# A change to a kernel

A Trainium2 kernel in raw Bass. Each change is traced through the code before it is run; then its result is given, and at the end why.

## The inputs

From the reference program:

~~~python
D_MODEL = 1024
BATCH = 1
SEQ = 512
DEPTH = 1
HEAD_DIM = 64
NSA_HEADS = 8
NSA_KV_GROUPS = 2
SWA_HEADS = 8
SWA_KV_GROUPS = 2
FOX_HEADS = 8
MIX_WIDTH = 8 * HEAD_DIM
N_BRANCH = 3
Q_BLOCK = 128
CMP_LEN = 32
CMP_STRIDE = 16
CMP_HIDDEN = 256
SLC_LEN = 64
SLC_TOPK = 8
NSA_WINDOW = 256
SWA_WINDOW = 128
N_BUCKETS = 32
MAX_DISTANCE = 128
D_FF = 256 * ((8 * D_MODEL // 3 + 255) // 256)
CONV_WIDTH = 3
RMS_EPS = 1e-6
NEG_INF = -1e30
FORCE_SCORE = 1e9
N_QK_GAINS = 6
KV_A = NSA_KV_GROUPS * HEAD_DIM
KV_B = SWA_KV_GROUPS * HEAD_DIM
IN_SPLITS = (
    ('a_q', NSA_HEADS * HEAD_DIM), ('a_kc', KV_A), ('a_vc', KV_A), ('a_ks', KV_A), ('a_vs', KV_A),
    ('a_kw', KV_A), ('a_vw', KV_A), ('a_gate', NSA_HEADS * 3),
    ('b_q', SWA_HEADS * HEAD_DIM), ('b_k', KV_B), ('b_v', KV_B),
    ('c_q', FOX_HEADS * HEAD_DIM), ('c_k', FOX_HEADS * HEAD_DIM), ('c_v', FOX_HEADS * HEAD_DIM),
    ('c_f', FOX_HEADS),
    ('merge', N_BRANCH * D_MODEL),
)
DEPTH_2 = 2
def setup_inputs(seed=0):
    out = dict(first_inputs(seed))
    for name, value in second_inputs(seed + 1).items():
        if name != "x":
            out[name + "_2"] = value
    return out
def setup_inputs(seed=0):
    import zlib
    import numpy as np
    out = dict(_drawn_inputs(seed))
    spreads = {}
    factors = {'qk_gain': 2.922,
     'sinks': 7.727,
     'conv_b': 3.78,
     'b_ada_2': 2.752,
     'q_scale_2': 8.0,
     'k_scale_2': 8.0,
     'sgu_ln_g_2': 25.069,
     'sgu_ln_b_2': 25.059,
     'b_spatial_2': 25.528,
     'w_branch_a_2': 3.224}
    for name, (base, spread) in spreads.items():
        noise = np.random.default_rng([zlib.crc32(name.encode()), seed]).standard_normal(out[name].shape)
        drawn = base * np.exp(spread * noise) if base else spread * noise
        out[name] = jnp.asarray(drawn.astype(out[name].dtype))
    for name, factor in factors.items():
        out[name] = (out[name] * factor).astype(out[name].dtype)
    return out
~~~

## The kernel

This version passes the check below. Parts that the changes do not touch are left out, as marked.

~~~python
from contextlib import ExitStack
import numpy as np
import concourse.bass as bass
from concourse import mybir
F32 = mybir.dt.float32
R32 = mybir.dt.float32r
ACT = mybir.ActivationFunctionType
ALU = mybir.AluOpType
AX = mybir.AxisListType
P = 128
T = 512
TT = T // P
D = 1024
DK = D // P
HD = 64
H = 8
# ... lines 17 to 20 left out
FH = FT // 2
N_CMP = 31
CMP_HID = 256
L_TAB = 384
LAYERS = 2
# ... lines 26 to 30 left out
SMALL = 4 * DK + 2
# ... lines 32 to 42 left out
    block = ((p // HD) == (c // HD)).astype(np.float32)
# ... lines 44 to 75 left out
    before = (np.arange(P)[:, None] < np.arange(P)[None, :]).astype(np.float32)
    count = np.broadcast_to(np.arange((T // P + 1) * P, dtype=np.float32), (P, (T // P + 1) * P))
# ... lines 78 to 93 left out
    def __init__(self, sem, eng):
        self.sem, self.n, self.eng = sem, 0, eng
# ... lines 96 to 100 left out
    def __init__(self, nc, dram):
        self.nc, self.dram, self.previous, self.stages = nc, dram, None, 0
    def sb(self, ctx, name, shape, dtype=F32):
        return ctx.enter_context(self.nc.sbuf_tensor(f"{name}_{self.stages}", shape, dtype))
# ... lines 105 to 113 left out
    def __init__(self, prog, names, pool_dma):
        self.prog, self.names, self.pool_dma = prog, names + pool_dma, pool_dma
# ... lines 116 to 120 left out
        self.block = nc.Block()
        block = self.block.__enter__()
        before = self.prog.previous
        if before is not None and before.sems:
            @block.sync
            def _(sp):
                for name, sem in zip(before.names, before.sems):
                    if name not in before.pool_dma:
                        sp.sem_clear(sem)
        if before is not None and before.pool_dma:
            @block.gpsimd
            def _(pool):
                for name, sem in zip(before.names, before.sems):
                    if name in before.pool_dma:
                        pool.dma_reset(range(sem.num, sem.num + 1))
                        pool.sem_clear(sem)
# ... lines 137 to 144 left out
    def __init__(self, prog, ctx, chunks, slots, size):
        self.nc, self.chunks, self.slots = prog.nc, chunks, slots
        self.mem = prog.sb(ctx, "weights", [P, slots, size])
        self.loaded = [ctx.enter_context(prog.nc.semaphore(f"weights_loaded_{i}")) for i in range(slots)]
        self.used = ctx.enter_context(prog.nc.semaphore("weights_used"))
        self.plan()
# ... lines 151 to 155 left out
        for c, parts in enumerate(chunks):
            total[c % self.slots] += 16 * len(parts)
            self.need.append(total[c % self.slots])
    def slot(self, c, k, n, at=0):
# ... lines 160 to 169 left out
    def clear(self, sp):
        for sem in self.loaded + [self.used]:
            sp.sem_clear(sem)
# ... lines 173 to 175 left out
    def __init__(self, prog, ctx, ring, pieces):
        self.ring, self.pieces = ring, pieces
        self.hi = prog.sb(ctx, "pieces_hi", [P, self.BUFFERS, 4, P], R32)
        self.lo = prog.sb(ctx, "pieces_lo", [P, self.BUFFERS, 4, P], R32)
# ... lines 180 to 204 left out
class Modulation:
    def __init__(self, prog, ctx, cond, first, end, buffers):
        self.buffers = buffers
        self.prog, self.cond, self.first, self.end = prog, cond, first, end
# ... lines 209 to 211 left out
        self.bank = prog.ps(ctx, "ada_sums", [P, 4 * (end - first)])
        self.loaded = [ctx.enter_context(prog.nc.semaphore(f"ada_loaded_{first}_{i}")) for i in range(self.buffers)]
        self.row = ctx.enter_context(prog.nc.semaphore(f"ada_row_{first}"))
        self.summed = ctx.enter_context(prog.nc.semaphore(f"ada_summed_{first}"))
# ... lines 216 to 251 left out
        cols = slice(4 * self.first, 4 * self.end)
        with prog.stage("biased") as (block, s):
            @block.tensor
            def _(pe):
                self.sum_columns(pe, self.all_rows)
# ... lines 257 to 268 left out
            def _(sp):
                for sem in self.loaded + [self.row, self.summed]:
                    sp.sem_clear(sem)
# ... lines 272 to 276 left out
        def _(act):
            for k in range(src.shape[1]):
                act.copy(hi[:, k, :], src[:, k, :]).then_inc(s["hi_ready"], 1)
        @block.vector
        def _(dve):
            for k in range(src.shape[1]):
                dve.wait_ge(s["hi_ready"], k + 1)
                dve.tensor_tensor(lo[:, k, :], src[:, k, :], hi[:, k, :].bitcast(F32), ALU.subtract)
def rows(w, k=DK):
    return w.rearrange("(k p) n -> p k n", p=P)
def vectors(prog, ring, groups, also=()):
# ... lines 288 to 290 left out
        bank = prog.ps(ctx, "lines_turned", [P, len(groups), P])
# ... lines 292 to 304 left out
            def _(pe):
                pe.wait_ge(s["loaded"], 16 * sum(len(views) for dst, views in groups))
                for i, (dst, views) in enumerate(groups):
                    n = dst.shape[-1]
                    last = pe.transpose(bank[:, i, 0:n], lines[0:n, i, :], prog.ident[0:n, 0:n])
                last.then_inc(s["turned"], 1)
            @block.vector
            def _(dve):
                dve.wait_ge(s["turned"], 1)
                for i, (dst, views) in enumerate(groups):
                    dve.tensor_copy(dst, bank[:, i, 0:dst.shape[-1]])
def as_rows(view):
    return view.rearrange("(k p) -> k p", p=P)
ALL, LEFT, RIGHT = slice(0, P), slice(0, HD), slice(HD, P)
# ... lines 319 to 336 left out
            def _(pe):
                for k in range(DK):
                    pe.wait_ge(s["squared"], k + 1)
                    pe.matmul(total[:, :], prog.ones[:, :], sq[:, k % 2, :], start=(k == 0),
                              stop=(k == DK - 1)).then_inc(s["summed"], 1)
# ... lines 342 to 354 left out
        gather = prog.gather
# ... lines 356 to 394 left out
def transpose_tiles(prog, jobs, pieces=1):
    nc = prog.nc
    with ExitStack() as ctx:
        banks = prog.ps(ctx, "turned", [P, 4, T])
# ... lines 399 to 411 left out
            def _(dve):
                for j in range(0, len(jobs), 2):
                    dve.wait_ge(s["turned"], j + 1)
                    dve.tensor_copy(jobs[j][1], bank(j)).then_inc(s["emptied_dve"], 1)
            @block.scalar
            def _(act):
                for j in range(1, len(jobs), 2):
                    act.wait_ge(s["turned"], j + 1)
                    act.copy(jobs[j][1], bank(j)).then_inc(s["emptied_act"], 1)
# ... lines 421 to 424 left out
        banks = prog.ps(ctx, "products", [P, 4, T])
        pieces = []
        for j, (chunk, w, parts) in enumerate(tiles):
# ... lines 428 to 432 left out
            def _(sp):
                ring.run_ahead(sp, end)
# ... lines 435 to 610 left out
        at, listed = 0, []
# ... lines 612 to 633 left out
    for part in range(2):
# ... lines 635 to 642 left out
    chunks, at = first_chunks(d)
# ... lines 644 to 658 left out
            prog.gather = prog.sb(heads, "gather", [P, NORM_W])
# ... lines 660 to 663 left out
                def _(sp):
                    for t in range(TT):
                        sp.dma_start(x_tok[:, t, :], d["x"][0, t * P:(t + 1) * P, :]).then_inc(s["loaded"], 16)
                    sp.dma_start(prog.gather[:, :], d["cst_norm"]).then_inc(s["loaded"], 16)
                    sp.wait_ge(s["loaded"], 16 * TT + 16)
                @block.gpsimd
                def _(pool):
                    pool.memset(prog.zeros[:, :], 0.0)
# ... lines 672 to 695 left out
                def _(act):
                    act.activation(cond, cond, ACT.Silu)
# ... lines 698 to 725 left out
            def _(sp):
                ring.clear(sp)
# ... lines 728 to 781 left out
    parts = []
# ... lines 783 to 822 left out
            def _(act):
                act.activation(w_tok[:, :, P:P + 3 * H], w_tok[:, :, P:P + 3 * H], ACT.Sigmoid)
# ... lines 825 to 828 left out
            def _(act):
                act.copy(near[:, :, P:3 * P], tables[:, :, T - 2 * P:T])
            @block.vector
            def _(dve):
                dve.tensor_tensor(near[:, :, 0:P], tables[:, :, T - 3 * P:T - 2 * P],
                                  prog.window.unsqueeze(1).to_broadcast([P, H, P]), ALU.add)
                for h in range(H):
                    g = w_tok[:, 0, P + 3 * h:P + 3 * h + 1]
                    dve.tensor_scalar(factors[:, h:h + 1], g, prog.seen, None, ALU.mult)
# ... lines 838 to 873 left out
        banks = prog.ps(ctx, "hidden", [P, 4, T])
# ... lines 875 to 877 left out
            def _(sp):
                for which in range(2):
                    sp.dma_start(w2[:, which, :, :], rows(d["cmp_w2"][0, which], 2)).then_inc(s["loaded"], 16)
                ring.run_ahead(sp, at["cmp_w1"] + 2)
# ... lines 882 to 923 left out
            def _(act):
                for j in range(4):
                    act.wait_ge(s["hidden_ready"], j + 1)
                    act.activation(hid[:, j // 2, j % 2, :], banks[:, j, 0:2 * N_CMP],
                                   ACT.Gelu_apprx_tanh).then_inc(s["gelu_ready"], 1)
# ... lines 929 to 940 left out
            def _(sp):
                sp.dma_start(sinks[:, 0, :], d["sinks"].to_broadcast([P, H])).then_inc(s["loaded"], 16)
            @block.vector
            def _(dve):
                dve.wait_ge(s["loaded"], 16)
                dve.tensor_scalar(sinks[:, 1, :], sinks[:, 0, :], -1.0, None, ALU.mult)
# ... lines 947 to 992 left out
                def _(sp):
                    sp.dma_start(fb[:, :], d["forget_bias"].rearrange("a h -> h a")).then_inc(s["loaded"], 16)
# ... lines 995 to 1003 left out
                def _(pool):
                    pool.memset(right[:, :, :], 0.0).then_inc(s["ones_ready"], 1)
                    pool.memset(left[:, :], 0.0).then_inc(s["ones_ready"], 1)
# ... lines 1007 to 1037 left out
def merge_branches(prog, ring, c0, h, oT, y, n_branch, ada=None):
# ... lines 1039 to 1060 left out
            def _(sp):
                ring.run_ahead(sp, c0 + n)
# ... lines 1063 to 1153 left out
def residual_product(prog, ring, c0, y, xT, factor=None, ada=None):
    nc = prog.nc
    with ExitStack() as ctx:
        banks = prog.ps(ctx, "banks", [P, 4, T])
# ... lines 1158 to 1164 left out
            def _(sp):
                ring.run_ahead(sp, c0 + 2)
# ... lines 1167 to 1176 left out
            def _(act):
                for i in range(2 * DK):
                    if ada and i % 2 == 0:
                        ada.load(act, ADA_B + ADA_C * (i // 2 - 1))
                    split.round(act, s, i)
# ... lines 1182 to 1221 left out
                def _(sp):
                    ring.run_ahead(sp, c0 + (FH + 1) // 2)
# ... lines 1224 to 1312 left out
                def _(sp):
                    ring.run_ahead(sp, c1 + DK // 2)
# ... lines 1315 to 1323 left out
                def _(act):
                    for i in range(n * DK):
                        if i % n == 0:
                            ada.load(act, ada_down + ADA_D * (i // n - 1))
                        split.round(act, s, i)
# ... lines 1329 to 1344 left out
EXPERTS, TOP, GROUPS, TOP_GROUPS = 64, 8, 8, 4
# ... lines 1346 to 1358 left out
        at, listed = 0, []
# ... lines 1360 to 1378 left out
class Experts:
    WHOLE, FIRST, SECOND = range(3)
    def __init__(self, prog, ctx, l):
        d = prog.dram
        self.l = l
        self.mem = prog.sb(ctx, "experts", [P, 3, EXPERT])
        self.up_loaded = [ctx.enter_context(prog.nc.semaphore(f"up_loaded_{i}")) for i in range(3)]
        self.down_loaded = [ctx.enter_context(prog.nc.semaphore(f"down_loaded_{i}")) for i in range(3)]
        self.shared = [d["ws_gate_2"][l], d["ws_up_2"][l], d["ws_down_2"][l]]
        self.routed = [d["w_gate_2"], d["w_up_2"], d["w_down_2"]]
    def up(self, slot):
        return self.mem[:, slot, 0:4 * DK * P].rearrange("p (h k n) -> p h k n", h=2, k=DK)
    def down(self, slot):
        return self.mem[:, slot, 4 * DK * P:6 * DK * P].rearrange("p (k n) -> p k n", k=2)
    def first_loads(self, sp, plan):
        es = [sp.value_load(plan[0:1, at:at + 1], min_val=0, max_val=EXPERTS - 1) for at in (0, P, P + 1)]
# ... lines 1395 to 1404 left out
                     self.routed[2][self.l, e].rearrange("(p k) n -> p (k n)", p=P)).then_inc(self.down_loaded[slot], 16)
# ... lines 1406 to 1411 stand in the diff
        sq = prog.sb(ctx, "squares", [P, 2, T])
# ... lines 1413 to 1416 left out
        with prog.stage("total_ready", "mean_ready", "centred", "squared", "summed", "root_ready",
# ... lines 1418 to 1428 left out
            def _(act):
# ... lines 1430 to 1435 left out
                act.activation(root[:, :], total[:, 1, :], ACT.Sqrt, bias=prog.ln_eps[:, 0:1],
                               scale=1.0 / D).then_inc(s["root_ready"], 1)
# ... lines 1438 to 1467 left out
        banks = prog.ps(ctx, "products", [P, 4, T])
# ... lines 1469 to 1506 left out
            def _(pool):
                pool.memset(prog.zeros[:, :], 0.0)
# ... lines 1509 to 1706 left out
def spatial_gating(prog, l, v, oT):
    nc, d = prog.nc, prog.dram
    with ExitStack() as ctx:
# ... lines 1710 to 1717 left out
        banks = prog.ps(ctx, "mixed", [P, 2, T])
        with prog.stage("loaded", "turned", "w_ready", "wide_ready", "b_ready", "mixed_ready", "step") as (block, s):
            @block.sync
            def _(sp):
                sp.dma_start(w_s[:, :, :], d["w_spatial_2"][l].rearrange("g i j -> i g j")).then_inc(s["loaded"], 16)
                sp.dma_start(b_s[:, :], d["b_spatial_2"][l]).then_inc(s["loaded"], 16)
                sp.dma_start(pairs[:, :], d["cst_pairs"]).then_inc(s["loaded"], 16)
# ... lines 1725 to 1746 left out
            def _(act):
                for j in range(2):
                    act.wait_ge(s["turned"], j + 1)
                    act.copy(w_sT[:, 4 * j:4 * j + 4, :].rearrange("p g i -> p (g i)"), turned[:, j, :]).then_inc(s["w_ready"], 1)
            @block.vector
            def _(dve):
# ... lines 1753 to 1756 left out
                for m in range(4):
                    dve.wait_ge(s["mixed_ready"], m + 1)
                    for_each = b_wide[:, m:m + 1, :].to_broadcast([P, TT, P])
# ... lines 1760 to 1775 stand in the diff
        rstd = prog.sb(ctx, "rstd", [P, TT, 2])
        score = prog.sb(ctx, "score", [P, TT, EXPERTS])
        left = prog.sb(ctx, "left_over", [P, TT, EXPERTS])
# ... lines 1779 to 1785 left out
        halves, wholes, odd, odd_from, last_seat = [
            prog.sb(ctx, name, [P, EXPERTS]) for name in ("halves", "wholes", "odd", "odd_from", "last_seat")]
# ... lines 1788 to 1792 left out
        found = prog.sb(ctx, "found", [P, 2, 2, 2])
        cols = prog.sb(ctx, "cols", [P, 20])
# ... lines 1795 to 1797 left out
        before, index = prog.before, prog.index
        banks = prog.ps(ctx, "banks", [P, 8, T])
        router_ps = banks[:, 2:2 + TT, 0:EXPERTS]
        count_ps = banks[:, 2, 0:EXPERTS]
        place_ps = banks[:, 3, 0:TT * EXPERTS].rearrange("p (t e) -> p t e", t=TT)
        plan_ps = banks[:, 0, :].rearrange("p (i n) -> p i n", i=4)
        shared_ps = [[banks[:, 6 - 2 * m + j, :] for m in range(2)] for j in range(2)]
# ... lines 1805 to 1811 stand in the diff
                    sp.dma_start(shared_up[:, j, :, :], rows(experts.shared[j])).then_inc(s["shared_loaded"], 16)
                sp.dma_start(shared_down[:, :, :], rows(experts.shared[2], 2)).then_inc(shared_down_loaded, 16)
                sp.wait_ge(s["h_copied"], 2 * TT)
                sp.dma_start(d["tokens"].rearrange("(t p) n -> p t n", p=P), h_tok[:, :, :]).then_inc(s["stored"], 16)
                sp.wait_ge(s["plan_ready"], 1)
                experts.first_loads(sp, plan)
                sp.wait_ge(s["stored"], 16)
            @block.tensor
            def _(pe):
# ... lines 1821 to 1839 left out
                def turn_h(i):
# ... lines 1841 to 1845 left out
                    for m in range(4):
# ... lines 1847 to 1854 stand in the diff
                for t in range(TT):
# ... lines 1856 to 1875 left out
                pe.wait_ge(s["shared_loaded"], 32)
                shared_product(0, 0)
                shared_product(1, 0)
                pe.wait_ge(s["cols_ready"], 1)
                pe.wait_ge(s["h_copied"], 2 * TT)
# ... lines 1881 to 1887 stand in the diff
                act.wait_ge(s["moments_ready"], TT)
                act.activation(root[:, :], moments[:, :, 1], ACT.Sqrt, bias=prog.ln_eps[:, 0:1]).then_inc(s["root_ready"], 1)
                act.wait_ge(s["offset_ready"], 1)
                for t in range(TT):
                    act.activation(rows_hat[:, t, 0:512], banks[:, 2 * t, :], ACT.Identity, bias=rstd[:, t, 1:2],
# ... lines 1893 to 1909 left out
            def _(dve):
# ... lines 1911 to 1974 left out
                dve.sem_inc(s["chosen"], 1)
                one = prog.ones[:, 0:EXPERTS]
                def scalar(out, in0, a, op, b=None, op2=None):
                    link(dve.tensor_scalar(out, in0, a, b, op) if op2 is None else dve.tensor_scalar(out, in0, a, b, op, op2))
                def tensors(out, in0, in1, op):
                    link(dve.tensor_tensor(out, in0, in1, op))
# ... lines 1981 to 1994 left out
                link(dve.scalar_tensor_tensor(out=odd[:, :], in0=wholes[:, :], scalar=-2.0, in1=halves[:, :],
# ... lines 1996 to 1998 left out
                link(dve.tensor_tensor_scan(wholes_to, one, wholes[:, :], 0.0, ALU.mult, ALU.add))
# ... lines 2000 to 2006 stand in the diff
                tensors(four, three, n_wholes, ALU.add)
# ... lines 2008 to 2023 stand in the diff
                dve.wait_ge(s["early"], 2)
                tensors(more[:, :, :, :], to[:, :, :].unsqueeze(2).to_broadcast(quad),
                        x4[:, :, :].unsqueeze(3).to_broadcast(quad), ALU.is_le)
                link(dve.tensor_reduce(experts_at, more[:, :, :, :], AX.X, ALU.add))
                tensors(fewer[:, :, :], odd_from[:, :].unsqueeze(1).to_broadcast(pair),
# ... lines 2029 to 2050 left out
                dve.sem_inc(s["cols_ready"], 1)
                dve.wait_ge(s["counted"], 2)
                link(dve.scalar_tensor_tensor(out=seat[:, :, :], in0=place_ps, scalar=1.0, in1=sel[:, :, :],
                                              op0=ALU.add, op1=ALU.mult))
                dve.wait_ge(s["plan_turned"], 1)
                link(dve.tensor_copy(plan[:, 0:2 * P].rearrange("p (i n) -> p i n", i=2), plan_ps[0:1, 0:4:2, :]))
# ... lines 2057 to 2078 stand in the diff
        hidT = prog.sb(ctx, "hid_turned", [P, 2, FF])
        y = prog.sb(ctx, "y_seats", [P, 2, D])
        find_ps = prog.ps(ctx, "find_ps", [P, T])
        turn_ps = prog.ps(ctx, "turn_ps", [P, 2, T])
# ... lines 2083 to 2094 stand in the diff
            def end_of(eng):
                return eng.value_load(plan[0:1, 2 * P:2 * P + 1], min_val=15, max_val=31)
            def past(j, n):
                return not isinstance(j, int) or j >= n
            def all_waited(eng, sems, n):
                for sem in sems:
                    eng.wait_ge(sem, n)
            def experts_of(eng, r, b):
                return [eng.value_load(plan[0:1, bass.ds(at, 1)], min_val=0, max_val=EXPERTS - 1)
                        for at in ((r,) if b == 0 else (P + 2 * r, P + 2 * r + 1))]
            @block.sync
            def _(sp):
                def load_up(r, b):
                    es = experts_of(sp, r, b)
# ... lines 2109 to 2112 left out
                def load_down(r, b):
                    es = experts_of(sp, r, b)
# ... lines 2115 to 2128 left out
                load_down(end, 1)
            @block.gpsimd
# ... lines 2131 to 2147 stand in the diff
                    pool.sem_inc(s["go"], 1)
# ... lines 2149 to 2159 stand in the diff
                def both(r):
                    gather(r + 1, 0)
                    scatter(r - 1, 1)
                    gather(r + 1, 1)
# ... lines 2164 to 2168 left out
                for b in range(2):
                    pool.wait_ge(scattered[b], 16 * end + 16)
                    pool.wait_ge(gathered[b], 16 * end + 32)
            @block.tensor
            def _(pe):
                def find(r, b):
                    j = 2 * r + b
                    es = experts_of(pe, r, b) if b == 0 else []
# ... lines 2177 to 2191 stand in the diff
                    if past(j, 1):
                        pe.wait_ge(s["copied_dve"], j)
# ... lines 2194 to 2198 left out
                def up(r, b):
                    j = 2 * r + b
                    for i in range(b + 1):
                        pe.wait_ge(experts.up_loaded[b + i], 32 * (r + 1))
# ... lines 2203 to 2220 left out
                def down(r, b):
                    j = 2 * r + b
                    for i in range(b + 1):
                        pe.wait_ge(experts.down_loaded[b + i], 16 * (r + 1))
                    pe.wait_ge(s["hid_copied"], j + 1)
                    for side in range(2):
                        if past(j, 1):
                            pe.wait_ge(s["y_dve"] if side == 0 else s["y_act"], j)
                        for k in range(2):
                            for i, part in enumerate((ALL,) if b == 0 else halves):
                                made = pe.matmul(y_ps[part, side, :], hidT[:, b, k * P + part.start:k * P + part.stop],
                                                 experts.down(b + i)[:, k, side * 512:(side + 1) * 512],
# ... lines 2233 to 2244 stand in the diff
                up(0, 1)
# ... lines 2246 to 2264 left out
            def _(act):
# ... lines 2266 to 2283 left out
                def weigh(r, b):
# ... lines 2285 to 2289 left out
                    act.activation(y[:, b, 512:1024], y_ps[:, 1, :], ACT.Copy,
                                   scale=share[:, bass.ds(j, 1)]).then_inc(s["y_act"], 1)
# ... lines 2292 to 2314 left out
            def _(dve):
                def match(r, b):
                    j = 2 * r + b
# ... lines 2318 to 2346 stand in the diff
                    if past(r, 1):
# ... lines 2348 to 2359 left out
                def weigh(r, b):
                    j = 2 * r + b
                    dve.wait_ge(s["noted"], j + 1)
                    if past(j, 2):
                        dve.wait_ge(scattered[b], 16 * r)
                    dve.tensor_scalar(write_at[:, b:b + 1], note[:, bass.ds(j, 1), 0], float(T * TOP), None,
                                      ALU.add).then_inc(s["write_noted"], 1)
                    dve.tensor_tensor(share[:, bass.ds(j, 1)], note[:, bass.ds(j, 1), 1], note[:, bass.ds(j, 1), 2],
                                      ALU.add).then_inc(s["shared_out"], 1)
                    all_waited(dve, down_made[b], 2 * r + 1)
# ... lines 2370 to 2381 stand in the diff
                product(0, 0)
                copy(0, 1)
                match(2, 0)
                keep(1, 1)
# ... lines 2386 to 2404 left out
def combine(prog, shared_down, hid, shared_loaded, xT, factor):
# ... lines 2406 to 2408 left out
    with ExitStack() as ctx:
        rows_sb = prog.sb(ctx, "rows_sb", [P, 2 * TT, half_r, D])
        banks = prog.ps(ctx, "turned_sum", [P, DK, T])
        with prog.stage(*[f"loaded_{j}" for j in range(2 * TT)], "halved", "paired", "turned") as (block, s):
            @block.sync
            def _(sp):
                for j in range(2 * TT):
                    t, part = j // 2, j % 2
                    sp.dma_start(rows_sb[:, j, :, :],
                                 results[t, :, part * half_r:(part + 1) * half_r, :]).then_inc(s[f"loaded_{j}"], 16)
            @block.tensor
            def _(pe):
# ... lines 2421 to 2425 left out
                for j in range(2 * TT):
                    t, part = j // 2, j % 2
                    cols = slice(t * P, (t + 1) * P)
# ... lines 2429 to 2447 left out
def second_block(prog, xT, all_mod, late):
    nc, d = prog.nc, prog.dram
    with ExitStack() as ctx:
        router = prog.sb(ctx, "router", [P, LAYERS, DK, EXPERTS])
        rb = prog.sb(ctx, "router_bias", [P, LAYERS, EXPERTS])
        lists = prog.sb(ctx, "lists", [P, sum(LISTS)])
        prog.before, prog.count, prog.index, prog.limits, prog.steps, prog.behind, prog.absent, prog.turns = [
            lists[:, sum(LISTS[0:i]):sum(LISTS[0:i + 1])] for i in range(len(LISTS))]
# ... lines 2456 to 2459 left out
        for l in range(LAYERS):
            mod = all_mod[:, 6 * DK * l:6 * DK * (l + 1)]
            small = late[:, 32 + l * SMALL:32 + (l + 1) * SMALL]
            norms = small[:, 0:4 * DK].rearrange("p (i k) -> p i k", i=4)
# ... lines 2464 to 2470 left out
                    prog.gather = prog.sb(heads, "gather", [P, SELECT_2])
# ... lines 2472 to 2486 left out
                    def _(sp):
                        ring.clear(sp)
            with ExitStack() as summed, ExitStack() as moe:
                shared_down = prog.sb(summed, "shared_down", [P, 2, D])
                hid = prog.sb(summed, "hid_shared", [P, 2, T])
                shared_loaded = summed.enter_context(nc.semaphore("shared_down_loaded"))
                experts = Experts(prog, moe, l)
                sel = prog.sb(moe, "chosen", [P, TT, EXPERTS])
                seat = prog.sb(moe, "seat", [P, TT, EXPERTS])
# ... lines 2496 to 2508 stand in the diff
                    @block.sync
                    def _(sp):
                        sp.sem_clear(shared_loaded)
            layer_norm(prog, xT, norms[:, 2, :], norms[:, 3, :])
def store(prog, xT, out):
    nc = prog.nc
    with ExitStack() as ctx:
# ... lines 2516 to 2518 left out
        with prog.stage("stored") as (block, s):
            @block.sync
            def _(sp):
                for t in range(TT):
                    sp.dma_start(out[0, t * P:(t + 1) * P, :], x_tok[:, t, :]).then_inc(s["stored"], 16)
                sp.wait_ge(s["stored"], 16 * TT)
def build(nc, dram, out):
    prog = Program(nc, dram)
    dram["scratch"] = nc.dram_tensor("scratch", [H, P * L_TAB], F32, kind="Internal").ap()
    dram["tokens"] = nc.dram_tensor("tokens", [T, D], F32, kind="Internal").ap()
    dram["results"] = nc.dram_tensor("results", [T * TOP, D], F32, kind="Internal").ap()
    with ExitStack() as ctx:
        square = prog.sb(ctx, "square", [P, CST_W])
        prog.ones = prog.sb(ctx, "ones", [P, P])
        prog.eps = prog.sb(ctx, "eps", [P, 1])
        prog.ln_eps = prog.sb(ctx, "ln_eps", [P, 1])
        prog.ident = square[:, IDENT:IDENT + P]
        prog.block_ones = square[:, BLOCK:BLOCK + P]
        prog.window = square[:, WIN:WIN + P]
        prog.causal = square[:, CAUSAL:CAUSAL + T]
        prog.seen = square[:, SEEN:SEEN + 1]
        prog.fox = square[:, FOXSEL:FOXSEL + H]
        xT = prog.sb(ctx, "xT", [P, DK, T])
        with prog.stage("loaded") as (block, s):
            @block.sync
            def _(sp):
                sp.dma_start(square[:, :], dram["cst_square"]).then_inc(s["loaded"], 16)
                sp.wait_ge(s["loaded"], 16)
            @block.gpsimd
            def _(pool):
                pool.memset(prog.ones[:, :], 1.0)
                pool.memset(prog.eps[:, :], RMS_EPS)
                pool.memset(prog.ln_eps[:, :], LN_EPS)
        mod = prog.sb(ctx, "all_mod", [P, 6 * DK * LAYERS])
        late = prog.sb(ctx, "late", [P, 32 + LAYERS * SMALL])
# ... lines 2554 to 2562 left out
def kernel(**inputs):
# ... lines 2564 to 2566 left out
    arrays, dram = {}, {}
# ... lines 2568 to 2571 left out
        dram[name] = nc.dram_tensor(f"in_{name}_dram", a.shape, mybir.dt.from_np(a.dtype), kind="ExternalInput").ap()
# ... lines 2573 to 2575 left out
~~~

## The check

Each version is built for the chip and then run in the instruction-level simulator with its race detector on. The run must end, and the outputs must be finite and agree with the reference within bounds. A version can fail by a data race, a semaphore race, a deadlock, NaN or inf, wrong values, a read of memory that it has not written, or a refusal by the build. The simulator fills memory that was never written with NaN and refuses most reads of bytes that still belong to an earlier tile. The race detector takes semaphore waits and drains, with what follows from them, as order. Queue order serves between TensorE's matmuls and transposes, except in the row-tile case below; on another engine it does not order a compute instruction's write after an earlier compute instruction's read, whatever the distance. It also counts as data races, when nothing orders them, two engines on one PSUM bank and 32-partition quadrant, reads included; two matmuls from different row tiles of one tiling mode into one bank and quadrant; and two Pool instructions in which different Q7 cores both read or both write the same 16 partitions, the cores being counted from each operand's start partition. A wait on an engine's compute instruction covers its earlier compute instructions. Most reads of SBUF or PSUM bytes last written under another tensor's name are refused, padding included.

## Change 1, to the kernel above

~~~diff
--- before.py
+++ after.py
@@ -1406,6 +1406,55 @@
     def clear(self, sp):
         for sem in self.up_loaded + self.down_loaded:
             sp.sem_clear(sem)
+class Passes:
+    def __init__(self, prog, ctx):
+        nc = prog.nc
+        self.halves = (LEFT, RIGHT)
+        self.seats = prog.sb(ctx, "seats", [P, 2, TT, P], R32)
+        self.picked = prog.sb(ctx, "picked", [P, TT, 2, 4], R32)
+        self.note = prog.sb(ctx, "note", [P, P, 3])
+        self.read_at = ctx.enter_context(nc.sbuf_tensor(f"read_at_{prog.stages}", [P, 2], mybir.dt.uint32))
+        self.x = prog.sb(ctx, "x_seats", [P, 2, D])
+        self.gathered = [ctx.enter_context(nc.semaphore(f"gathered_{b}")) for b in range(2)]
+    def parts(self, b):
+        return (ALL,) if b == 0 else self.halves
+    def select(self, prog, dve, b, es, firsts, seat, info):
+        if b == 1:
+            for i, e in enumerate(es):
+                dve.tensor_copy(self.picked[:, :, i:i + 1, :], info[:, :, bass.ds(e, 1), :])
+        for t in range(TT):
+            for i, e in enumerate(es):
+                part = self.parts(b)[i]
+                last = dve.tensor_scalar(self.seats[:, b, t, part], prog.count[:, 0:part.stop - part.start], firsts[i],
+                                         seat[:, t, bass.ds(e, 1)], ALU.add, ALU.is_equal)
+        return last
+    def find(self, pe, b, e, info, out):
+        for t in range(TT):
+            if b == 0:
+                last = pe.matmul(out[:, 0:4], self.seats[:, b, t, :], info[:, t, bass.ds(e, 1), :], start=(t == 0),
+                                 stop=(t == TT - 1))
+            else:
+                last = pe.matmul(out[:, 0:8], self.seats[:, b, t, :],
+                                 self.picked[:, t, :, :].rearrange("p i n -> p (i n)"), start=(t == 0),
+                                 stop=(t == TT - 1))
+        return last
+    def keep_reads(self, dve, b, out):
+        for i, part in enumerate(self.parts(b)):
+            last = dve.tensor_scalar(self.read_at[part, b:b + 1], out[part, 4 * i:4 * i + 1], float(T), None, ALU.add)
+        return last
+    def keep_notes(self, dve, b, j, out):
+        for i, part in enumerate(self.parts(b)):
+            last = dve.tensor_copy(self.note[part, bass.ds(j, 1), :].rearrange("p a n -> p (a n)"),
+                                   out[part, 4 * i + 1:4 * i + 4])
+        return last
+    def gather(self, prog, pool, b, last_token):
+        return pool.indirect_dma_start(self.x[:, b, :], None, prog.dram["tokens"],
+                                       bass.IndirectOffsetOnAxis(ap=self.read_at[:, b:b + 1], axis=0),
+                                       bounds_check=last_token, oob_is_err=False)
+    def clear(self, pool):
+        for sem in self.gathered:
+            pool.dma_reset(range(sem.num, sem.num + 1))
+            pool.sem_clear(sem)
 def layer_norm(prog, xT, gain, shift):
     nc = prog.nc
     with ExitStack() as ctx:
@@ -1760,16 +1809,16 @@
                     link(dve.tensor_tensor(work[:, m % 2, :].rearrange("p (t i) -> p t i", t=TT),
                                            banks[:, m % 2, :].rearrange("p (t i) -> p t i", t=TT), for_each, ALU.add))
                     link(dve.tensor_tensor(oT[:, m, :], oT[:, m, :], work[:, m % 2, :], ALU.mult))
-def route_tokens(prog, experts, late_norms, mod, xT, rw, rb, shared_down, shared_down_loaded,
+def route_tokens(prog, experts, passes, late_norms, mod, xT, rw, rb, shared_down, shared_down_loaded,
                  hid, sel, seat, info, plan, base):
     nc, d = prog.nc, prog.dram
     gain, shift = late_norms[:, 0, :], late_norms[:, 1, :]
     with ExitStack() as ctx:
         hT = prog.sb(ctx, "hT_e", [P, DK, T])
-        h_tok = prog.sb(ctx, "h_tok", [P, TT, D])
         shared_up = prog.sb(ctx, "shared_up", [P, 2, DK, FF])
+        rows_hat = prog.sb(ctx, "rows_hat", [P, TT, D])
+        h_tok = rows_hat
         by_turns = h_tok[:, :, :].rearrange("p t (k a) -> p t a k", k=DK)
-        rows_hat = prog.sb(ctx, "rows_hat", [P, TT, D])
         stats = prog.sb(ctx, "stats", [P, TT, 2, 6])
         moments = prog.sb(ctx, "moments", [P, TT, 2])
         root = prog.sb(ctx, "root", [P, TT])
@@ -1805,7 +1854,22 @@
         with prog.stage("shared_loaded", "folded", "rows_turned", "stats_ready", "moments_ready", "root_ready", "rstd_ready",
                         "offset_ready", "normalised_act", "normalised_dve", "early", "back_made", "x_made", "h_made", "made", "scored", "step", "h_turned",
                         "h_copied", "stored", "gate_made", "up_made", "silu_ready", "chosen", "counted", "cols_ready",
-                        "plan_turned", "plan_ready") as (block, s):
+                        "plan_turned", "plan_ready", "cleared", "matched", "found", "noted",
+                        "read_noted", "go") as (block, s):
+            find_ps = [banks[:, 1, 16 * b:16 * b + 8] for b in range(2)]
+            def experts_of(eng, b):
+                return [eng.value_load(plan[0:1, at:at + 1], min_val=0, max_val=EXPERTS - 1)
+                        for at in ((0,) if b == 0 else (P, P + 1))]
+            @block.gpsimd
+            def _(pool):
+                pool.memset(passes.x[:, :, :], 0.0).then_inc(s["cleared"], 1)
+                last_token = pool.to_reg(T - 1)
+                pool.wait_ge(s["cleared"], 1)
+                pool.wait_ge(s["stored"], 16)
+                for b in range(2):
+                    pool.wait_ge(s["read_noted"], b + 1)
+                    pool.sem_inc(s["go"], 1)
+                    passes.gather(prog, pool, b, last_token).then_inc(passes.gathered[b], 16)
             @block.sync
             def _(sp):
                 for j in range(2):
@@ -1847,8 +1911,13 @@
                         last = pe.transpose(banks[:, i % 2, m * P:(m + 1) * P], hT[:, 4 * j + m, t * P:(t + 1) * P],
                                             prog.ident[:, :])
                     last.then_inc(s["h_turned"], 1)
-                def shared_product(j, m):
+                def shared_product(j, m, hook=False):
                     for k in range(DK):
+                        if hook and k == 5:
+                            pe.wait_ge(s["plan_ready"], 1)
+                            e = experts_of(pe, 0)[0]
+                            pe.wait_ge(s["matched"], 1)
+                            passes.find(pe, 0, e, info, find_ps[0]).then_inc(s["found"], 1)
                         last = pe.matmul(shared_ps[j][m], shared_up[:, j, k, m * P:(m + 1) * P], hT[:, k, :],
                                          start=(k == 0), stop=(k == DK - 1))
                     last.then_inc(s["up_made"] if j else s["gate_made"], 1)
@@ -1881,7 +1950,9 @@
                 for i in range(4):
                     last = pe.matmul(plan_ps[:, i, :], wide[:, i, :], prog.ident[:, :], start=True, stop=True)
                 last.then_inc(s["plan_turned"], 1)
-                shared_product(0, 1)
+                shared_product(0, 1, hook=True)
+                pe.wait_ge(s["matched"], 2)
+                passes.find(pe, 1, None, info, find_ps[1]).then_inc(s["found"], 1)
                 shared_product(1, 1)
             @block.scalar
             def _(act):
@@ -2000,7 +2071,7 @@
                 tensors(odd_from[:, :], odd_to, odd[:, :], ALU.subtract)
                 scalar(last_seat[:, :], halves[:, :], -1.0, ALU.add, float(SEATS), ALU.mult)
                 n_odd, n_wholes = to[:, 0, EXPERTS - 1:EXPERTS], to[:, 1, EXPERTS - 1:EXPERTS]
-                four, three, passes, left_over, late, past_odd, gap, lacking = [
+                four, three, n_rounds, left_over, late, past_odd, gap, lacking = [
                     cols[:, i:i + 1] for i in (0, 1, 2, 3, 4, 5, 6, 7)]
                 by_either, firsts, ranges, starts = cols[:, 8:10], cols[:, 10:12], cols[:, 12:14], cols[:, 14:16]
                 tensors(three, n_wholes, n_odd, ALU.add)
@@ -2008,16 +2079,16 @@
                 tensors(less[:, :, :], prog.steps.rearrange("p (a b) -> p a b", a=2),
                         cols[:, 0:2].unsqueeze(2).to_broadcast([P, 2, 32]), ALU.is_lt)
                 link(dve.tensor_reduce(by_either, less[:, :, :], AX.X, ALU.add))
-                tensors(passes, cols[:, 8:9], cols[:, 9:10], ALU.max)
+                tensors(n_rounds, cols[:, 8:9], cols[:, 9:10], ALU.max)
                 scalar(plan[:, 2 * P:2 * P + 1], cols[0:1, 2:3], -1.0, ALU.add)
-                scalar(left_over, n_wholes, passes, ALU.subtract, 0.0, ALU.max)
+                scalar(left_over, n_wholes, n_rounds, ALU.subtract, 0.0, ALU.max)
                 xo, xw = x4[:, 0, 0:1], x4[:, 1, 1:2]
                 tensors(xo, three, prog.behind, ALU.add)
                 tensors(past_odd, index, n_odd, ALU.subtract)
                 tensors(late, past_odd, left_over, ALU.is_ge)
                 link(dve.scalar_tensor_tensor(out=gap, in0=late, scalar=left_over, in1=past_odd, op0=ALU.mult,
                                               op1=ALU.subtract))
-                tensors(xw, passes, gap, ALU.subtract)
+                tensors(xw, n_rounds, gap, ALU.subtract)
                 tensors(firsts, index.to_broadcast([P, 2]), to[:, :, EXPERTS - 1], ALU.is_lt)
                 pair, quad = [P, 2, EXPERTS], [P, 2, 2, EXPERTS]
                 experts_at, seats_at = found[:, 0, :, :], found[:, 1, :, :]
@@ -2057,22 +2128,27 @@
                 dve.sem_inc(s["plan_ready"], 1)
                 link(dve.tensor_copy(base[:, :, :], plan_ps[:, 1:4:2, :]))
                 scalar(seat[:, :, :], seat[:, :, :], -1.0, ALU.add)
+                one_of, two_of = experts_of(dve, 0), experts_of(dve, 1)
+                passes.select(prog, dve, 0, one_of, [base[:, 0, 0:1]], seat, info)
                 link(dve.tensor_tensor_scan(turn[:, :, :].rearrange("p t e -> p (t e)"), prog.ones[:, 0:1].to_broadcast([P, TT * EXPERTS]),
                                             sel[:, :, :].rearrange("p t e -> p (t e)"), 0.0, ALU.mult, ALU.add))
                 tensors(turn[:, :, :], turn[:, :, :], sel[:, :, :], ALU.subtract)
                 tensors(info[:, :, :, 1], turn[:, :, :], prog.turns.unsqueeze(2).to_broadcast([P, TT, EXPERTS]), ALU.add)
+                dve.sem_inc(s["matched"], 1)
+                passes.select(prog, dve, 1, two_of, [base[:, 1, i:i + 1] for i in range(2)], seat,
+                              info).then_inc(s["matched"], 1)
+                for b in range(2):
+                    dve.wait_ge(s["found"], b + 1)
+                    passes.keep_reads(dve, b, find_ps[b]).then_inc(s["read_noted"], 1)
+                    passes.keep_notes(dve, b, b, find_ps[b]).then_inc(s["noted"], 1)
                 shared_hidden(0)
                 shared_hidden(1)
-def routed_experts(prog, experts, seat, info, plan, base):
+def routed_experts(prog, experts, passes, seat, info, plan, base):
     nc, d = prog.nc, prog.dram
     with ExitStack() as ctx:
-        seats = prog.sb(ctx, "seats", [P, 2, TT, P], R32)
-        note = prog.sb(ctx, "note", [P, P, 3])
+        note, x, gathered, halves = passes.note, passes.x, passes.gathered, passes.halves
         share = prog.sb(ctx, "share", [P, P])
-        picked = prog.sb(ctx, "picked", [P, TT, 2, 4], R32)
-        read_at = ctx.enter_context(nc.sbuf_tensor(f"read_at_{prog.stages}", [P, 2], mybir.dt.uint32))
         write_at = ctx.enter_context(nc.sbuf_tensor(f"write_at_{prog.stages}", [P, 2], mybir.dt.uint32))
-        x = prog.sb(ctx, "x_seats", [P, 2, D])
         xT = prog.sb(ctx, "x_turned", [P, 2, DK, P])
         gated = prog.sb(ctx, "gated", [P, 2, FF])
         hid = prog.sb(ctx, "hid_seats", [P, 2, FF])
@@ -2083,12 +2159,11 @@
         up_ps = prog.ps(ctx, "up_ps", [P, 2, T])
         hid_ps = prog.ps(ctx, "hid_ps", [P, T])
         y_ps = prog.ps(ctx, "y_ps", [P, 2, T])
-        halves = (LEFT, RIGHT)
         with prog.stage("matched", "found", "noted", "read_noted", "turned", "copied_dve", "copied_act",
                         "up_made_0", "up_made_1", "up_made_2", "silu_ready", "hid_ready", "hid_turned", "hid_copied",
-                        "down_made_0", "down_made_1", "down_made_2", "write_noted", "y_dve", "y_act", "cleared", "go", "shared_out",
-                        pool_dma=("gathered_0", "gathered_1", "scattered_0", "scattered_1")) as (block, s):
-            gathered, scattered = (s["gathered_0"], s["gathered_1"]), (s["scattered_0"], s["scattered_1"])
+                        "down_made_0", "down_made_1", "down_made_2", "write_noted", "y_dve", "y_act", "go", "shared_out",
+                        pool_dma=("scattered_0", "scattered_1")) as (block, s):
+            scattered = (s["scattered_0"], s["scattered_1"])
             up_made = ((s["up_made_0"],), (s["up_made_1"], s["up_made_2"]))
             down_made = ((s["down_made_0"],), (s["down_made_1"], s["down_made_2"]))
             whole, first, second = experts.WHOLE, experts.FIRST, experts.SECOND
@@ -2131,17 +2206,13 @@
             def _(pool):
                 def gather(r, b):
                     j = 2 * r + b
-                    pool.wait_ge(s["cleared"], 1)
                     pool.wait_ge(s["read_noted"], j + 1)
                     if past(j, 2):
                         pool.wait_ge(s["turned"], j - 1)
                     pool.sem_inc(s["go"], 1)
-                    pool.indirect_dma_start(x[:, b, :], None, d["tokens"],
-                                            bass.IndirectOffsetOnAxis(ap=read_at[:, b:b + 1], axis=0),
-                                            bounds_check=last_token, oob_is_err=False).then_inc(gathered[b], 16)
+                    passes.gather(prog, pool, b, last_token).then_inc(gathered[b], 16)
                 def scatter(r, b):
                     j = 2 * r + b
-                    pool.wait_ge(s["cleared"], 1)
                     pool.wait_ge(s["write_noted"], j + 1)
                     pool.wait_ge(s["y_dve"], j + 1)
                     pool.wait_ge(s["y_act"], j + 1)
@@ -2149,11 +2220,8 @@
                     pool.indirect_dma_start(d["results"],
                                             bass.IndirectOffsetOnAxis(ap=write_at[:, b:b + 1], axis=0), y[:, b, :],
                                             None, bounds_check=last_row, oob_is_err=False).then_inc(scattered[b], 16)
-                pool.memset(x[:, :, :], 0.0).then_inc(s["cleared"], 1)
                 end = end_of(pool)
                 last_token, last_row = pool.to_reg(T - 1), pool.to_reg(TOP * T - 1)
-                gather(0, 0)
-                gather(0, 1)
                 gather(1, 0)
                 gather(1, 1)
                 scatter(0, 0)
@@ -2177,15 +2245,7 @@
                     pe.wait_ge(s["matched"], j + 1)
                     if past(j, 1):
                         pe.wait_ge(s["noted"], j)
-                    for t in range(TT):
-                        if b == 0:
-                            last = pe.matmul(find_ps[:, 0:4], seats[:, b, t, :], info[:, t, bass.ds(es[0], 1), :],
-                                             start=(t == 0), stop=(t == TT - 1))
-                        else:
-                            last = pe.matmul(find_ps[:, 0:8], seats[:, b, t, :],
-                                             picked[:, t, :, :].rearrange("p i n -> p (i n)"), start=(t == 0),
-                                             stop=(t == TT - 1))
-                    last.then_inc(s["found"], 1)
+                    passes.find(pe, b, es[0] if es else None, info, find_ps).then_inc(s["found"], 1)
                 def turn(r, b):
                     j = 2 * r + b
                     pe.wait_ge(gathered[b], 16 * (r + 1))
@@ -2233,12 +2293,11 @@
                                                  start=(k == 0), stop=(k == 1))
                                 if k == 1:
                                     made.then_inc(down_made[b][i], 1)
+                pe.sem_inc(s["found"], 2)
                 end = end_of(pe)
-                find(0, 0)
-                find(0, 1)
                 turn(0, 0)
+                up(0, 0)
                 find(1, 0)
-                up(0, 0)
                 turn(0, 1)
                 turn_hidden(0, 0)
                 find(1, 1)
@@ -2318,29 +2377,15 @@
                     es = experts_of(dve, r, b)
                     if past(j, 2):
                         dve.wait_ge(s["found"], j - 1)
-                    if b == 1:
-                        for i, e in enumerate(es):
-                            dve.tensor_copy(picked[:, :, i:i + 1, :], info[:, :, bass.ds(e, 1), :])
-                    for t in range(TT):
-                        for i, e in enumerate(es):
-                            part = ALL if b == 0 else halves[i]
-                            at = base[:, b, bass.ds((b + 1) * r + i, 1)]
-                            last = dve.tensor_scalar(seats[:, b, t, part], prog.count[:, 0:part.stop - part.start], at,
-                                                     seat[:, t, bass.ds(e, 1)], ALU.add, ALU.is_equal)
-                    last.then_inc(s["matched"], 1)
+                    firsts = [base[:, b, bass.ds((b + 1) * r + i, 1)] for i in range(b + 1)]
+                    passes.select(prog, dve, b, es, firsts, seat, info).then_inc(s["matched"], 1)
                 def keep(r, b):
                     j = 2 * r + b
                     dve.wait_ge(s["found"], j + 1)
                     if past(j, 2):
                         dve.wait_ge(gathered[b], 16 * r)
-                    for i, part in enumerate((ALL,) if b == 0 else halves):
-                        last = dve.tensor_scalar(read_at[part, b:b + 1], find_ps[part, 4 * i:4 * i + 1], float(T),
-                                                 None, ALU.add)
-                    last.then_inc(s["read_noted"], 1)
-                    for i, part in enumerate((ALL,) if b == 0 else halves):
-                        last = dve.tensor_copy(note[part, bass.ds(j, 1), :].rearrange("p a n -> p (a n)"),
-                                               find_ps[part, 4 * i + 1:4 * i + 4])
-                    last.then_inc(s["noted"], 1)
+                    passes.keep_reads(dve, b, find_ps).then_inc(s["read_noted"], 1)
+                    passes.keep_notes(dve, b, j, find_ps).then_inc(s["noted"], 1)
                 def copy(r, b):
                     j = 2 * r + b
                     dve.wait_ge(s["turned"], j + 1)
@@ -2370,12 +2415,10 @@
                     dve.wait_ge(s["shared_out"], j + 1)
                     dve.tensor_scalar(y[:, b, 0:512], y_ps[:, 0, :], share[:, bass.ds(j, 1)], None,
                                       ALU.mult).then_inc(s["y_dve"], 1)
+                for sem in (s["matched"], s["read_noted"], s["noted"]):
+                    dve.sem_inc(sem, 2)
                 end = end_of(dve)
-                match(0, 0)
-                match(0, 1)
-                keep(0, 0)
                 match(1, 0)
-                keep(0, 1)
                 copy(0, 0)
                 match(1, 1)
                 keep(1, 0)
@@ -2496,13 +2539,17 @@
                 info = prog.sb(moe, "info", [P, TT, EXPERTS, 4], R32)
                 base = prog.sb(moe, "base", [P, 2, P])
                 plan = moe.enter_context(nc.sbuf_tensor(f"plan_{prog.stages}", [1, 2 * P + 1], mybir.dt.int32))
-                route_tokens(prog, experts, norms, mod, xT, router[:, l, :, :], rb[:, l, :], shared_down, shared_loaded,
+                passes = Passes(prog, moe)
+                route_tokens(prog, experts, passes, norms, mod, xT, router[:, l, :, :], rb[:, l, :], shared_down, shared_loaded,
                              hid, sel, seat, info, plan, base)
-                routed_experts(prog, experts, seat, info, plan, base)
+                routed_experts(prog, experts, passes, seat, info, plan, base)
                 with prog.stage("none") as (block, s):
                     @block.sync
                     def _(sp):
                         experts.clear(sp)
+                    @block.gpsimd
+                    def _(pool):
+                        passes.clear(pool)
                 moe.close()
                 combine(prog, shared_down, hid, shared_loaded, xT, mod[:, GATE2:GATE2 + DK])
                 with prog.stage("none") as (block, s):
~~~

### Trace

1. The diff, in order.
   - `Passes` is new: `seats`, `picked`, `note`, `read_at`, `x`, semaphores `gathered_0/1`, and helpers `select`, `find`, `keep_reads`, `keep_notes`, `gather`, `clear`.
   - In `route_tokens`, `h_tok` becomes an alias of `rows_hat`, so one [P, TT, D] tensor goes.
   - Its stage gains `cleared`, `matched`, `found`, `noted`, `read_noted`, `go`. `find_ps` is two 8-column windows of `banks[:, 1]`. A Pool block clears `x` and issues two gathers.
   - `shared_product` gets a hook at k == 5 that runs find 0. Find 1 follows `shared_product(0, 1)`.
   - The column name `passes` becomes `n_rounds`.
   - The DVE tail gains the two selects, `keep_reads` and `keep_notes`.
   - `routed_experts` loses the allocations, the memset, the `cleared` waits and round 0 of gather, find, match and keep. PE gains `sem_inc(found, 2)`; DVE gains increments of 2 on `matched`, `read_noted`, `noted`. PE's `up(0, 0)` moves before `find(1, 0)`.
   - `second_block` makes `Passes` and clears its semaphores from Pool.

2. Space. `Passes` holds, per partition, `seats` 2·4·128·4 = 4096 B, `picked` 4·2·4·4 = 128 B, `note` 128·3·4 = 1536 B, `read_at` 8 B and `x` 2·1024·4 = 8192 B. That is 13960 B newly live during routing, while the removed `h_tok` was 4·1024·4 = 16384 B. Routing shrinks; the later stage holds the same tensors as before. No space fault.

3. Alias. Does a write through `h_tok` hit rows that PE still reads as `rows_hat`? The writes come after transposes of `hT`, which is made from the back-transposed rows. The waits that order the halves stand in left-out lines, so this stays open. Reads and writes are under one tensor name, so the name rule is met.

4. Name collision. `passes` was a column in the DVE code; with the new parameter it would have shadowed the object. Every printed use is renamed: `tensors(n_rounds, ...)`, `scalar(left_over, n_wholes, n_rounds, ...)`, `tensors(xw, n_rounds, gap, ...)`. Closed.

5. Select 0 on DVE. `seat` and `base` are finished by links just before it. `matched` goes to 1 by `dve.sem_inc`, which by the Trainium skill's PSUM page is not by itself a completion signal when a sequencer makes the increment. Three later links stand between select 0 and that increment, the last being the write of `info[:, :, :, 1]`. The body of `link` is left out. The neighbouring `dve.sem_inc(s["cols_ready"], 1)` has the same form after links, which fits a link that waits on its own instruction, and such a wait covers select 0 too. Select 1 attaches its increment to its last instruction, so `matched` = 2 covers the copies into `picked`.

6. Deadlock. PE in `shared_product(0, 1, hook=True)` at k = 5 waits `plan_ready` ≥ 1 and `matched` ≥ 1. DVE needs `counted` and `plan_turned` for these, and PE has issued `plan_turned` already. DVE reaches `matched` 1 and 2 with no wait on `found`. PE then gives `found` 1, runs k = 5..7, waits `matched` ≥ 2 and gives `found` 2. Pool needs `stored` and `read_noted`, and neither PE nor DVE waits on Pool here. No cycle in the printed lines.

7. Hooked accumulation. Does find 0 with `start=True` clear the bits of the open group? The group's bank is `6 - 2·1 + 0` = 4, and find 0 writes bank 1. Zero regions are per bank, so the group at bank 4 keeps its bits. Bank 1's last PE users before find 0 are the `turn_h` transposes (`i % 2`); PE has waited `h_copied` ≥ 2·TT before the plan matmuls. Closed.

8. Bank 1 between PE and DVE. The windows are `banks[:, 1, 16 * b:16 * b + 8]`: columns 0..7 for b = 0 and 16..23 for b = 1, both in bank 1, all 128 partitions and so all four quadrants.
   - PE: wait `matched` ≥ 1, find 0, `found` = 1, matmuls k = 5, 6, 7 into bank 4, wait `matched` ≥ 2, find 1 (four matmuls into bank 1).
   - DVE: select 1, `matched` = 2, wait `found` ≥ 1, `keep_reads(0)` and `keep_notes(0)` reading columns 0..3 of bank 1, wait `found` ≥ 2, then the b = 1 reads.

   Does anything hold find 1 until DVE has read b = 0? Find 1 waits only on `matched` ≥ 2, which DVE gives before `keep_reads(0)`. DVE waits only on `found` ≥ 1, which PE gives before find 1. Both become free at about the same time. The three matmuls on PE are a delay, not an order.
   The replaced code had `if past(j, 1): pe.wait_ge(s["noted"], j)` ahead of each find, so j = 1 waited for `noted` ≥ 1. In `route_tokens` `noted` is incremented, and no printed line waits on it.
   Disjoint columns do not help: the Trainium skill's PSUM page states that a TensorE write and a VectorE read on one bank and quadrant collide even at disjoint columns. Nothing orders this pair.

9. Find 1 against the b = 1 reads: these wait `found` ≥ 2, so they are ordered.

10. Gathers. Pool waits `stored` ≥ 16 and `read_noted` ≥ b + 1, and the memset of `x` is waited through `cleared`. Offsets are written on DVE before `read_noted`. Each `gathered[b]` reaches 16; in `routed_experts`, `turn(0, b)` waits 16·(0 + 1) and `keep(1, b)` waits 16. Counts agree.

11. Counters in `routed_experts`. `match(1, 0)` has j = 2 and waits `found` ≥ 1, met by the added 2. `find(1, 0)` waits `matched` ≥ 3 and `noted` ≥ 2, with 2 already added. `gather(1, 0)` waits `read_noted` ≥ 3. Each starting value matches the removed two trips. `go` starts two lower; a wait on it, if any, is in left-out lines.

12. Clearing. `passes.clear` runs on Pool in a following stage, after Pool has waited for all gathers at the end of the routed stage. No clear meets a pending increment in the printed lines.

13. Weighing. The unordered pair on bank 1, PE's find 1 against DVE's `keep_reads(0)` and `keep_notes(0)`, is present on every run and does not depend on timing for a detector that takes only waits and drains, with what follows from them, as order between two engines. The alias of step 3 is only possible and rests on unseen lines. The forecast is that the first failure is reported as a data race on PSUM bank 1 in `route_tokens` of the first layer.

Verdict before the run: it fails with a data race (chance of passing: 5 in 100).

### Result

The version failed with a data race.

~~~text
PsumBankConflict: PSUM bank conflict (core 0): PE WRITE(banks_46) and the earlier DVE READ(banks_46) both use PSUM bank 1, partitions 0-31, and nothing orders them: the earlier instruction is DVE instruction #2033 and engine PE is only synchronized with DVE instructions through #2031.
Prior Instruction I-16303 : DVE TensorCopy out=[dt.float32@note_46_set:[[384, 128], [1, 3]]] in=[dt.float32@banks_46_set+513:[[4096, 128], [1, 3]]]  update:S[noted_47]++1
Current Instruction I-15882 :  PE Matmult wait:S[matched_47]>=2 out=[dt.float32@banks_46_set+528:[[4096, 128], [1, 8]]] in=[dt.float32r@picked_46_set:[[32, 128], [1, 8]], dt.float32r@seats_46_set+512:[[1024, 128], [1, 128]]] start_tensor_calc=True stop_tensor_calc=False tile_size=(128, 128) tile_position=(0, 0) 
~~~

## Trying a fix

Step 8 found it: PE's matmul at `banks_46_set+528` is find 1 (column 16), the DVE read at +513 (column 1) is `keep_notes(0)`, #2033, beyond #2031. PE needs a wait for `noted` ≥ 1 before find 1; the later `keep_notes(0)` covers `keep_reads(0)` too.

~~~diff
--- before.py
+++ after.py
@@ -1953,4 +1953,5 @@
                 shared_product(0, 1, hook=True)
                 pe.wait_ge(s["matched"], 2)
+                pe.wait_ge(s["noted"], 1)
                 passes.find(pe, 1, None, info, find_ps[1]).then_inc(s["found"], 1)
                 shared_product(1, 1)
~~~

`noted` reaches 1 when `keep_notes(0)` completes, after both reads of find 0, so find 1 follows them. DVE reaches that point needing only `found` ≥ 1, which PE has already given, so no cycle arises; the second increment of `noted` waits for `found` ≥ 2 and so follows the new wait. No space is added. What remains is the left-out lines: the alias of `h_tok`, a possible wait on `go`, and the reordered rounds of `routed_experts`, none of which the stopped run reached in full. Chance of passing: 85 in 100.

The patched version passed the check.

The passing run confirms the cause; the patched version was not run on a chip. The wait cures the fault, since DVE's reads of find 0 now end before find 1 writes bank 1. It gives up the overlap of those reads with find 1 and keeps the rest of the change. "none of which the stopped run reached in full" is too broad: `pe.wait_ge(s["h_copied"], 2 * TT)` precedes find 1, so the copies counted there were done.

## Why change 1 failed

The deciding rule is in the Trainium skill's PSUM page: PE writing and VectorE reading one bank and quadrant collide even at disjoint columns. Before the change, `pe.wait_ge(s["noted"], j)` in `find` held the second find back until the first result had been read. A chip is exposed to PSUM_COLLISION and wrong reads whenever the two overlap (not run).

The trace in hindsight. The forecast was right. Step 8 decided it and holds: it found both windows in one bank and the missing `noted` wait. Steps 3 and 5 rested on left-out lines: the ordering round the `h_tok` alias and the body of `link`. The patched version keeps both the alias and the bare `dve.sem_inc(s["matched"], 1)`, so the check has no objection to either; for a chip neither is run. The `go` counter of step 11, also left open, is likewise unchanged in the patched version.

To carry over. When work that uses a PSUM bank is moved, look for the wait that used to order one engine's access before another engine's to the same bank and quadrant, such as the second matmul after the read of the first result; disjoint columns do not replace it.
